# A change to a kernel

A Trainium2 kernel in Tile. Each change is traced through the code before it is run; then its result is given, and at the end why.

## The inputs

From the reference program:

~~~python
D_MODEL = 1024
BATCH = 1
SEQ = 512
DEPTH = 2
GRID_W = 64
CTX_LEN = 256
EPS = 1e-6
D_CONV = 256
CONV_GROUPS = 4
CONV_W = 3
D_SGU = 256
SGU_HEADS = 4
SGU_HEAD_DIM = D_SGU // SGU_HEADS
SGU_CHUNK = 128
N_HEADS = 8
N_KV_HEADS = 2
HEAD_DIM = 64
Q_PER_KV = N_HEADS // N_KV_HEADS
D_ATTN = N_HEADS * HEAD_DIM
WINDOW = 128
BLOCK = 128
ROPE_THETA = 10000.0
ROPE_AXIS_DIM = HEAD_DIM // 2
ROPE_FREQS = ROPE_AXIS_DIM // 2
D_MIX = D_CONV + D_SGU + D_ATTN
CONV_END = 3 * D_CONV
SGU_END = CONV_END + 2 * D_SGU
Q_END = SGU_END + D_ATTN
K_END = Q_END + N_KV_HEADS * HEAD_DIM
D_IN = K_END + N_KV_HEADS * HEAD_DIM
N_KEYS = 128
N_EXPERTS = N_KEYS * N_KEYS
PEER_HEADS = 8
PEER_TOPK = 16
PEER_DQ = 256
PEER_DHALF = PEER_DQ // 2
EXPERT_CHUNK = 128
kernel_name = "hybrid_parallel_heads_peer_dit"
_drawn_inputs = setup_inputs
def setup_inputs(seed: int = 0) -> dict:
    key = jax.random.key(seed)
    ks = jax.random.split(key, 24)
    n = jax.random.normal
    f32 = jnp.float32
    return {
        "x": n(ks[0], (BATCH, SEQ, D_MODEL), f32),
        "c": n(ks[1], (BATCH, D_MODEL), f32),
        "ctx": n(ks[2], (BATCH, CTX_LEN, D_MODEL), f32),
        "c_ctx": n(ks[3], (D_MODEL,), f32),
        "w_ada": n(ks[4], (DEPTH, D_MODEL, 6 * D_MODEL), f32) * (0.5 * D_MODEL ** -0.5),
        "b_ada": n(ks[5], (DEPTH, 6 * D_MODEL), f32) * 0.02,
        "norm1_g": 1.0 + 0.05 * n(ks[6], (DEPTH, D_MODEL), f32),
        "norm2_g": 1.0 + 0.05 * n(ks[7], (DEPTH, D_MODEL), f32),
        "w_in": n(ks[8], (DEPTH, D_MODEL, D_IN), f32) * D_MODEL ** -0.5,
        "conv_w": n(ks[9], (DEPTH, CONV_W, D_CONV), f32) * CONV_W ** -0.5,
        "sgu_norm_g": 1.0 + 0.05 * n(ks[10], (DEPTH, D_SGU), f32),
        "sgu_w": n(ks[11], (DEPTH, SGU_HEADS, SGU_CHUNK, SGU_CHUNK), f32) * SGU_CHUNK ** -0.5,
        "sgu_b": 1.0 + 0.1 * n(ks[12], (DEPTH, SGU_HEADS, SGU_CHUNK), f32),
        "attn_sink": 0.5 * n(ks[13], (DEPTH, N_HEADS), f32),
        "mix_norm_g": 1.0 + 0.05 * n(ks[14], (DEPTH, D_MIX), f32),
        "w_out": n(ks[15], (DEPTH, D_MIX, D_MODEL), f32) * D_MIX ** -0.5,
        "peer_wq": n(ks[16], (DEPTH, D_MODEL, PEER_HEADS * PEER_DQ), f32) * D_MODEL ** -0.5,
        "peer_keys": n(ks[17], (DEPTH, PEER_HEADS, 2, N_KEYS, PEER_DHALF), f32) * PEER_DHALF ** -0.5,
        "peer_u": n(ks[18], (DEPTH, N_EXPERTS, D_MODEL), f32) * D_MODEL ** -0.5,
        "peer_v": n(ks[19], (DEPTH, N_EXPERTS, D_MODEL), f32) * 0.5,
        "final_g": 1.0 + 0.05 * n(ks[20], (D_MODEL,), f32),
    }
def setup_inputs(seed=0):
    import zlib
    import numpy as np
    out = dict(_drawn_inputs(seed))
    spreads = {}
    factors = {'sgu_norm_g': 4.586, 'sgu_b': 3.064, 'attn_sink': 8.0}
    for name, (base, spread) in spreads.items():
        noise = np.random.default_rng([zlib.crc32(name.encode()), seed]).standard_normal(out[name].shape)
        drawn = base * np.exp(spread * noise) if base else spread * noise
        out[name] = __import__('jax').numpy.asarray(drawn.astype(out[name].dtype))
    for name, factor in factors.items():
        out[name] = (out[name] * factor).astype(out[name].dtype)
    return out
~~~

## The kernel

This version passes the check below. Parts that the changes do not touch are left out, as marked.

~~~python
import math
from contextlib import ExitStack
import numpy as np
import concourse.bass as bass
import concourse.tile as tile
from concourse import mybir
from concourse._compat import with_exitstack
F32 = mybir.dt.float32
F32R = mybir.dt.float32r
BF = mybir.dt.bfloat16
F16 = mybir.dt.float16
I32 = mybir.dt.int32
U32 = mybir.dt.uint32
AF = mybir.ActivationFunctionType
ALU = mybir.AluOpType
AX = mybir.AxisListType
PSUM = bass.MemoryType.PSUM
DRAM = bass.MemoryType.DRAM
P = 128
D = 1024
K = D // P
L = 512
C = 256
NL = L // P
NCT = C // P
DEPTH = 2
EPS = 1e-6
HEADS = 8
TOPK = 16
NKEYS = 128
NEG = -1e30
RSQ_MAGIC = float(0x5F3759DF)
CAND = [TOPK // (a + 1) for a in range(TOPK)]
OFFS = [sum(CAND[:a]) for a in range(TOPK)]
NCAND = sum(CAND)
GS = 8
GPAD = 1024
RAWB = 7
NGATH = [2, 1]
GT = 16
AHEAD = [76, 53]
AHP = [26, 26]
AHT = [40, 24]
TKP = [32, 0]
TKT = [64, 0]
TKE = [0, 0]
WSC = 4096.0
PWU = [0.5, 0]
PEND = [4, 4]
ADL = 1
ADF = [4, 1]
EARLY = [1, 1, 1]
PC_N1, PC_N2, PC_MIX, PC_SGU, PC_CONV, PC_BADA = 0, 8, 16, 24, 26, 32
PC_COLS = 80
SH1, S1, G1, SH2, S2, G2 = range(6)
@with_exitstack
def kernel_body(ctx: ExitStack, tc: tile.TileContext, a):
    nc = tc.nc
    out = a["out"]
    cpool = ctx.enter_context(tc.tile_pool(name="cpool", bufs=1))
    cur = {}
    tiny = ctx.enter_context(tc.tile_pool(name="tiny", bufs=2))
    hpool = ctx.enter_context(tc.tile_pool(name="hpool", bufs=1))
    psum = ctx.enter_context(tc.tile_pool(name="psum", bufs=2, space=PSUM))
    dram = ctx.enter_context(tc.tile_pool(name="dram", bufs=1, space=DRAM))
    uid = [0]
    def nm(s):
        uid[0] += 1
        return f"{s}_{uid[0]}"
    def T(pool, shape, dt, tag, bufs=None):
        kw = {} if bufs is None else {"bufs": bufs}
        return pool.tile(shape, dt, name=nm(tag), tag=tag, **kw)
    def ps_mm(shape=(P, 512)):
        return T(psum, list(shape), F32, "mm")
    def ps_sc(shape=(P, 1024)):
        return T(psum, list(shape), F32, "sc")
    def ps_tp(shape=(P, 512)):
        return T(psum, list(shape), F32, "tp")
    def const(name, shape, dt=F32, eng=None):
        t = cpool.tile(shape, dt, name="c_" + name)
        (eng or nc.gpsimd).dma_start(t, a[name])
        return t
    x_l = cpool.tile([P, K, L], F32, name="x_l")
    x_c = cpool.tile([P, K, C], F32, name="x_c")
    cc = const("cc", [P, K, 2], eng=nc.sync)
    comb = const("comb", [4, 2], eng=nc.sync)
    nc.gpsimd.dma_start(x_c, a["ctx"])
    for k in range(0, K, 4):
        nc.gpsimd.dma_start(x_l[:, k:k + 4], a["x"][:, k:k + 4])
    ident = const("ident", [P, P])
    pcol = cpool.tile([P, DEPTH, PC_COLS], F32, name="pcol")
    nc.gpsimd.dma_start(pcol, a["pcol"])
    fg = const("final_g", [P, K])
    rot = const("rot", [P, P])
    iota = const("iota", [P, P])
    offc = const("offc", [P, 2, TOPK])
    nsink = const("sink", [P, DEPTH, HEADS])
    mask_b = cpool.tile([P, 2, P], BF, name="mask_b")
    with tc.tile_pool(name="mload", bufs=1) as mload:
        mask_f = mload.tile([P, 2, P], F32, name="mask_f")
        nc.gpsimd.dma_start(mask_f, a["mask"])
        nc.vector.tensor_copy(mask_b, mask_f)
    ident_b = cpool.tile([P, P], BF, name="ident_b")
    nc.vector.tensor_copy(ident_b, ident)
    ident_r = cpool.tile([P, P], F32R, name="ident_r")
    nc.vector.tensor_copy(ident_r, ident)
    ones = cpool.tile([P, 2], F32, name="ones")
    nc.vector.memset(ones, 1.0)
    sil4 = cpool.tile([P, K, 4], F32, name="sil4")
    nc.vector.memset(sil4, 0.0)
    sil = sil4[:, :, 0:2]
    nc.scalar.activation(sil, cc, AF.Silu)
    cs = cpool.tile([P, K, 4], F32R, name="cs")
    nc.vector.tensor_copy(cs[:, :, 0:2], sil)
    nc.vector.tensor_tensor(cs[:, :, 2:4], sil, cs[:, :, 0:2].bitcast(F32), op=ALU.subtract)
    mods = cpool.tile([P, DEPTH, 48, 2], F32, name="mods")
    modA = cpool.tile([P, DEPTH, 2, K, 2], F32, name="modA")
    def mcol(l, part, k, s):
        return mods[:, l, part * K + k, s:s + 1]
    def load_split(src, shape=(P, K, P)):
        raw = T(cur["raw"], list(shape), F32, "raw")
        nc.sync.dma_start(raw, src)
        hi = T(cur["raw"], list(shape), F32R, "whi", bufs=cur["wb"])
        lo = T(cur["raw"], list(shape), F32R, "wlo", bufs=cur["wb"])
        nc.scalar.activation(hi, raw, AF.Copy)
        nc.vector.tensor_tensor(lo, raw, hi.bitcast(F32), op=ALU.subtract)
        return hi, lo
    def ada_q(st, l, part, hf, q):
        if q == 0:
            st["ps"] = ps_sc([4, 1024])[:, 0:512]
        ps = st["ps"]
        src = a["w_ada"][l, 2 * part + hf, q]
        if l == 0 and part in (SH1, S1) and q % 2 == 0:
            raw = T(cur["raw"], [P, 2, 512], F32, "raw")
            nc.sync.dma_start(raw, src)
            ops = [(sil4, raw)]
        else:
            ops = [(cs, w) for w in load_split(src, (P, 2, 512))]
        for j, (c_, w) in enumerate(ops):
            for kk in range(2):
                nc.tensor.matmul(ps, c_[:, 2 * q + kk], w[:, kk], start=(q == 0 and kk == 0 and j == 0),
                                 stop=(q == 3 and kk == 1 and j == len(ops) - 1))
        if q == 3:
            ada_fin(ps, l, part, hf)
    def ada_fin(ps, l, part, hf):
        row = T(tiny, [4, 512], F32, "ada_r")
        nc.scalar.activation(row, ps, AF.Copy)
        pc = ps_tp([P, 4, 2])
        for q in range(4):
# ... lines 150 to 159 left out
    def ada(l, parts):
        steps = []
        for p in parts:
            for hf in range(2):
                st = {}
                steps += [(lambda st=st, p=p, hf=hf, q=q: ada_q(st, l, p, hf, q)) for q in range(4)]
        return steps
    def rsqrt(dst, src, inv_n, n):
        v = T(tiny, [P, n], F32, "rq_v")
# ... lines 169 to 171 left out
        nc.vector.tensor_scalar(v, src, inv_n, EPS, op0=ALU.mult, op1=ALU.add)
        nc.vector.tensor_scalar(i1, v.bitcast(I32), 1, None, op0=ALU.logical_shift_right)
        nc.vector.tensor_scalar(i2, i1, -1.0, RSQ_MAGIC, op0=ALU.mult, op1=ALU.add)
        y = i2.bitcast(F32)
        for it in range(3):
# ... lines 177 to 181 left out
    def bcast_rows(dst, rstd_col, nt):
        for it in range(nt):
            nc.tensor.matmul(dst[:, it * P:(it + 1) * P], rstd_col(it).to_broadcast([P, P]), ident,
                             start=True, stop=True)
    def stat(st, acc, k, sl, tmp):
        xk = st["x"][:, k, sl]
        if k == 0:
            nc.scalar.activation(acc, xk, AF.Square)
        else:
            sq = tmp()
            nc.scalar.activation(sq, xk, AF.Square)
            nc.vector.tensor_tensor(acc, acc, sq, op=ALU.add)
    def stat_end(st, acc, t0, nt):
        ps = ps_tp([P, nt, 2])
        for it in range(nt):
            nc.tensor.matmul(ps[:, it], acc[:, it * P:(it + 1) * P], ones, start=True, stop=True)
        if st.get("rstd") is None:
            st["rstd"] = T(tiny, [P, st["nt"]], F32, "rstd_" + st["n"])
        rsqrt(st["rstd"][:, t0:t0 + nt], ps[:, :, 0], 1.0 / D, nt)
    def rows(st):
        rb = ps_mm([P, st["T"]])
        rstd, st["rstd"] = st["rstd"], None
        bcast_rows(rb, lambda it: rstd[:, it:it + 1], st["nt"])
        return rb
    def xr_tile(T_):
        return T(cur["np"], [P, 512], F32, "xr", bufs=cur["nb"])[:, :T_]
    def norm_split(st, l, j, pre=None):
        n, T_, s = st["n"], st["T"], st["m"]
        rb = rows(st) if pre is None else None
        hi = T(st["hp"], [P, K, T_], F32R, "hi_" + n)
        lo = T(st["hp"], [P, K, T_], F32R, "lo_" + n)
        for k in range(K):
            A = modA[:, l, j, k, s:s + 1]
            B = mcol(l, SH1 if j == 0 else SH2, k, s)
            if pre is None:
                xr = xr_tile(T_)
                nc.vector.scalar_tensor_tensor(xr, st["x"][:, k], A, rb, op0=ALU.mult, op1=ALU.mult)
# ... lines 219 to 221 left out
            nc.vector.scalar_tensor_tensor(lo[:, k], xr, B, hi[:, k].bitcast(F32), op0=ALU.add, op1=ALU.subtract)
        return hi, lo
    def norm_pre(st, dst):
        acc = dst[:, 0]
        for k in range(K):
            stat(st, acc, k, slice(0, st["T"]), lambda: xr_tile(st["T"]))
        stat_end(st, acc, 0, st["nt"])
    def norm_xr(st, l, dst):
        rb = rows(st)
        for k in range(K):
            nc.vector.scalar_tensor_tensor(dst[:, k], st["x"][:, k], modA[:, l, 0, k, st["m"]:st["m"] + 1], rb,
                                           op0=ALU.mult, op1=ALU.mult)
    def proj(w, h):
        (whi, wlo), (hhi, hlo) = w, h
        T_ = hhi.shape[2]
        ps = ps_mm([P, T_])
        for k in range(K):
            nc.tensor.matmul(ps, whi[:, k], hhi[:, k], start=(k == 0), stop=False)
            nc.tensor.matmul(ps, whi[:, k], hlo[:, k], start=False, stop=False)
            nc.tensor.matmul(ps, wlo[:, k], hhi[:, k], start=False, stop=(k == K - 1))
        return ps
    def proj_tok(src, h):
        hhi, hlo = h
        nt = hhi.shape[2] // P
        ps = ps_sc([P, nt, 256])
        for it in range(nt):
            sl = slice(it * P, (it + 1) * P)
            for q in range(2):
                whi, wlo = src[q]
                for k in range(4):
# ... lines 252 to 254 left out
                    nc.tensor.matmul(ps[:, it], hlo[:, kk, sl], whi[:, k], start=False, stop=(kk == K - 1))
        return ps
    st_l = {"n": "l", "T": L, "nt": NL, "x": x_l, "m": 0, "hp": hpool}
    st_c = {"n": "c", "T": C, "nt": NCT, "x": x_c, "m": 1}
    def layer(l):
        last = l == DEPTH - 1
        los = ExitStack()
        G = {}
        H2 = []
        gp = los.enter_context(tc.tile_pool(name=nm("gpool"), bufs=1))
        G["p"] = gp
        G["E"] = gp.tile([P, NGATH[l], P], I32, name=nm("E"))
        G["WC"] = gp.tile([P, NGATH[l], P], F32, name=nm("WC"))
        for it in range(NGATH[l]):
            G["ht", it] = T(gp, [P, D], F32, f"ht{it}")
            G["dots", it] = gp.tile([P, P], F32, name=nm("dots"))
            G["wg", it] = gp.tile([P, P], F32, name=nm("wg"))
            G["dst", it] = (x_c, 1, it) if not last else (x_l, 0, NL - NGATH[l] + it)
        def to_tok(h, g0, t0, n):
            hi, lo = h
            for it in range(n):
                sl = slice((t0 + it) * P, (t0 + it + 1) * P)
                for hf in range(2):
                    ps = ps_tp()
                    for k in range(4):
                        k_ = 4 * hf + k
                        nc.tensor.matmul(ps[:, k * P:(k + 1) * P], hi[:, k_, sl], ident_r, start=True, stop=False)
                        nc.tensor.matmul(ps[:, k * P:(k + 1) * P], lo[:, k_, sl], ident_r, start=False, stop=True)
                    nc.scalar.activation(G["ht", g0 + it][:, hf * 512:(hf + 1) * 512], ps, AF.Copy)
        def picks(II, JJ, W, sl):
            nc.vector.scalar_tensor_tensor(G["E"], II[:, sl].rearrange("p t h k -> p t (h k)"), float(NKEYS),
                                           JJ[:, sl].rearrange("p t h k -> p t (h k)"), op0=ALU.mult, op1=ALU.add)
            nc.vector.tensor_copy(G["WC"], W[:, sl].rearrange("p t h k -> p t (h k)"))
        G["to_tok"], G["picks"] = to_tok, picks
        with ExitStack() as es:
            rawp = es.enter_context(tc.tile_pool(name=nm("raw"), bufs=4 + l))
            cur.update(raw=rawp, wb=2 + l)
            mp = es.enter_context(tc.tile_pool(name=nm("mix"), bufs=1))
            wk = es.enter_context(tc.tile_pool(name=nm("mixw"), bufs=2))
            cmix = ExitStack()
            cp = cmix.enter_context(tc.tile_pool(name=nm("cmix"), bufs=1))
            st_c["hp"] = cp
            cur.update(np=wk, nb=2)
            full = [st_l] if last else [st_c, st_l]
            both = [st_c, st_l]
            q, kk, vt, y, vz = {}, {}, {}, {}, {}
            for st in both:
                n, T_, nt = st["n"], st["T"], st["nt"]
                kk[n] = mp.tile([P, T_], F32, name=nm("kk"))
                vt[n] = mp.tile([P, nt, P], F32, name=nm("vt"))
            for st in full:
                n, T_, nt = st["n"], st["T"], st["nt"]
                pool = mp if n == "l" else cp
                q[n] = pool.tile([P, 4, T_], F32, name=nm("q"))
                y[n] = pool.tile([P, K, T_], F32, name=nm("y"))
                vz[n] = pool.tile([P, nt, 256], F32, name=nm("vz"))
            H = {}
# ... lines 312 to 325 left out
            cos = mp.tile([P, L], F32, name=nm("cos"))
            nc.sync.dma_start(cos, a["cos"])
            sin = mp.tile([P, L], F32, name=nm("sin"))
            nc.sync.dma_start(sin, a["sin"])
            sguw = mp.tile([P, 4, P], F32, name=nm("sguw"))
            nc.sync.dma_start(sguw, a["sgu_w"][l])
            sgub = mp.tile([P, 2, P], F32, name=nm("sgub"))
            nc.sync.dma_start(sgub, a["sgu_b"][l])
            def rope(dst, ps):
                xs = T(wk, [P, L], F32, "rx", bufs=1)
                nc.scalar.activation(xs, ps, AF.Copy)
                pr = ps_tp([P, L])
                nc.tensor.matmul(pr, rot, xs, start=True, stop=True)
                t1 = T(wk, [P, L + 2], F32, "t2")[:, :L]
                nc.vector.tensor_tensor(t1, pr, sin, op=ALU.mult)
                nc.vector.tensor_tensor(dst, xs, cos, op=ALU.mult)
                nc.vector.tensor_tensor(dst, dst, t1, op=ALU.add)
            def put(st, blk, w):
# ... lines 344 to 349 left out
                elif blk == 15:
                    ps = proj(w, h)
                    vf = T(wk, [P, L], F32, "rx", bufs=1)[:, :T_]
                    nc.scalar.activation(vf, ps, AF.Copy)
                    pt = ps_tp([P, nt, P])
                    for it in range(nt):
                        nc.tensor.transpose(pt[:, it], vf[:, it * P:(it + 1) * P], ident)
                    nc.scalar.activation(vt[n], pt, AF.Copy)
                else:
                    ps = proj(w, h)
                    if blk == 14 or 10 <= blk <= 13:
# ... lines 361 to 363 left out
                        else:
                            nc.scalar.activation(dst, ps, AF.Copy)
                    elif blk in (6, 7):
                        nc.scalar.activation(y[n][:, blk - 4], ps, AF.Gelu_apprx_tanh)
                    else:
                        if blk < 4:
                            nc.scalar.activation(y[n][:, blk], ps, AF.Copy)
                        else:
                            do_conv(st, blk - 4, ps)
            def do_conv(st, b, ps):
                n, T_ = st["n"], st["T"]
                z = T(wk, [P, L + 2], F32, "t2")[:, :T_ + 2]
                nc.vector.memset(z[:, 0:1], 0.0)
                nc.vector.memset(z[:, T_ + 1:T_ + 2], 0.0)
                nc.vector.tensor_tensor(z[:, 1:T_ + 1], y[n][:, 2 + b], ps, op=ALU.mult)
                w = [pcol[:, l, PC_CONV + 2 * j + b:PC_CONV + 2 * j + b + 1] for j in range(3)]
                t = T(wk, [P, L + 2], F32, "t2")[:, :T_]
                nc.vector.tensor_scalar(t, z[:, 0:T_], w[0], None, op0=ALU.mult)
                nc.vector.scalar_tensor_tensor(t, z[:, 1:T_ + 1], w[1], t, op0=ALU.mult, op1=ALU.add)
                nc.vector.scalar_tensor_tensor(t, z[:, 2:T_ + 2], w[2], t, op0=ALU.mult, op1=ALU.add)
                nc.vector.tensor_tensor(y[n][:, b], t, y[n][:, b], op=ALU.mult)
# ... lines 385 to 410 left out
            def do_attn(st, n_, m):
# ... lines 412 to 454 left out
                for s in range(2):
                    pv_ = Ps[s][:, base - 128:640]
                    nc.vector.tensor_scalar(pv_, pv_, ri[:, s:s + 1], None, op0=ALU.mult)
                    pt = T(wk, [P, 640], F32, "pt")
                    nb = len(blocks)
                    for j0 in range(0, nb, 4):
                        j1 = min(nb, j0 + 4)
                        tp = ps_tp()
                        for j in range(j0, j1):
                            c0 = blocks[j][0]
                            nc.tensor.transpose(tp[:, (j - j0) * P:(j - j0 + 1) * P], Ps[s][:, c0:c0 + P], ident)
                        nc.scalar.activation(pt[:, j0 * P:j1 * P], tp[:, :(j1 - j0) * P], AF.Copy)
                    for j in range(nb):
                        nc.tensor.matmul(pv[s * 64:(s + 1) * 64, :], blocks[j][1][:, s * 64:(s + 1) * 64],
                                         pt[:, j * P:(j + 1) * P], start=(j == 0), stop=(j == nb - 1),
                                         skip_group_check=True)
                nc.scalar.activation(y[n][:, 4 + m, qs], pv, AF.Copy)
                if n_ == st["nt"] - 1:
                    merge_stat(st, m)
            nsk = T(tiny, [P, HEADS], F32, "nsk")
            nc.vector.tensor_scalar(nsk, nsink[:, l], -1.0, None, op0=ALU.mult)
            def group_norm(st, ks, acc):
                n, T_, nt = st["n"], st["T"], st["nt"]
                hi, lo = st["Y"]
                ps = ps_tp([P, nt, 2])
                for it in range(nt):
                    nc.tensor.matmul(ps[:, it], acc[:, it * P:(it + 1) * P], ones, start=True, stop=True)
                rstd = T(tiny, [P, nt], F32, "rstdg_" + n)
                rsqrt(rstd, ps[:, :, 0], 1.0 / (P * len(ks)), nt)
                rb = ps_mm([P, T_])
                bcast_rows(rb, lambda it: rstd[:, it:it + 1], nt)
                for k in ks:
                    xr = y[n][:, k]
                    nc.vector.tensor_tensor(xr, xr, rb, op=ALU.mult)
                    gc = pcol[:, l, PC_MIX + k:PC_MIX + k + 1]
                    nc.scalar.activation(hi[:, k], xr, AF.Copy, scale=gc)
                    nc.vector.scalar_tensor_tensor(lo[:, k], xr, gc, hi[:, k].bitcast(F32), op0=ALU.mult,
                                                   op1=ALU.subtract)
            def merge_start(st):
                n, T_, y_ = st["n"], st["T"], y[st["n"]]
                st["Y"] = [T(st["hp"], [P, K, T_], F32R, s + n) for s in ("hi_", "lo_")]
                sq = vz[n].rearrange("p n c -> p (n c)")
                for ks in ([0, 1], [2, 3]):
                    for j, k in enumerate(ks):
                        nc.scalar.activation(sq[:, j * T_:(j + 1) * T_], y_[:, k], AF.Square)
                    nc.vector.tensor_tensor(sq[:, :T_], sq[:, :T_], sq[:, T_:2 * T_], op=ALU.add)
                    group_norm(st, ks, sq[:, :T_])
            def merge_stat(st, m):
                n = st["n"]
                nc.scalar.activation(q[n][:, m], y[n][:, 4 + m], AF.Square)
                if m:
                    nc.vector.tensor_tensor(q[n][:, 0], q[n][:, 0], q[n][:, m], op=ALU.add)
                if m == 3:
                    group_norm(st, [4, 5, 6, 7], q[n][:, 0])
            def w_out(st, b):
                ps = proj(load_split(a["w_out"][l, b]), st["Y"])
                xk = st["x"][:, b]
                nc.vector.scalar_tensor_tensor(xk, ps, mcol(l, G1, b, st["m"]), xk, op0=ALU.mult, op1=ALU.add)
                acc = y[st["n"]][:, 0]
                stat(st, acc, b, slice(0, st["T"]), lambda: xr_tile(st["T"]))
                if b == K - 1:
                    stat_end(st, acc, 0, st["nt"])
            late = ada(1, [G1, SH2, S2, G2][ADL:])
            fillers = late if last else ada(0, [G1, SH2, S2, G2]) + ada(1, [SH1, S1] + [G1, SH2, S2, G2][:ADL])
            def fill(n):
                for _ in range(min(n, len(fillers))):
                    fillers.pop(0)()
# ... lines 522 to 532 left out
            fill(99)
            fillers += [lambda: do_sgu(st_l)]
            fillers += [(lambda m=m, n_=n_: do_attn(st_l, n_, m)) for m in range(4) for n_ in range(NL)]
            fillers += [(lambda b=b: w_out(st_l, b)) for b in range(K)]
            fillers += [lambda: H2.append(norm_split(st_l, l, 1))]
            if not last:
                do_sgu(st_c)
# ... lines 540 to 548 left out
                with ExitStack() as ct:
                    tp_ = ct.enter_context(tc.tile_pool(name=nm("ctopk"), bufs=1))
# ... lines 551 to 554 left out
                    W, II, JJ = [tp_.tile([P, NCT, HEADS, TOPK], F32, name=nm("wij")) for _ in range(3)]
                    topk(l, st_c, hc, W, II, JJ, tp_, 1, lambda hp: fill(1), EARLY[0])
                    picks(II, JJ, W, slice(0, NCT))
            fill(99)
# ... lines 559 to 562 left out
    def topk(l, st, h_, W, II, JJ, pool, nb, hook, early):
        n, T_, nt = st["n"], st["T"], st["nt"]
        SV = pool.tile([P, nt, HEADS, 2, TOPK], F32, name=nm("SV"))
        SIF = pool.tile([P, nt, HEADS, 2, TOPK], F32, name=nm("SIF"))
        FV = pool.tile([P, nt, HEADS, TOPK], F32, name=nm("FV"))
        N1 = TOPK - 1
        def top16(src, w, vals, idx):
            rep = T(pool, [P, P], F32, "rep", bufs=2)[:, :w]
            nc.vector.max(vals[:, 0:8], src)
            nc.vector.match_replace(rep, vals[:, 0:8], src, NEG)
            nc.vector.max(vals[:, 8:16], rep)
            nc.vector.max_index(idx[:, 0:8], vals[:, 0:8], src)
            nc.vector.max_index(idx[:, 8:16], vals[:, 8:16], rep)
        def t3(tag, dt=F32):
            return T(pool, [P, nt, TOPK], dt, tag, bufs=2)
        def head_top(h):
            cand = T(pool, [P, nt, NCAND], F32, "cand", bufs=2)
# ... lines 580 to 598 left out
            def stair(x, thr, d, res):
                nc.vector.tensor_tensor(ge, x.unsqueeze(3).to_broadcast(sh),
                                        thr.unsqueeze(1).unsqueeze(1).to_broadcast(sh), op=ALU.is_ge)
                nc.vector.tensor_tensor(ge, ge, d.unsqueeze(2).to_broadcast(sh), op=ALU.mult)
                nc.vector.tensor_reduce(res, ge, axis=AX.X, op=ALU.add)
# ... lines 604 to 607 left out
            oi = t3("oi", I32)
            nc.vector.tensor_scalar(oi, xi, 63, None, op0=ALU.bitwise_and)
            of = t3("of")
            nc.vector.tensor_copy(of, oi)
# ... lines 612 to 617 left out
        for hp in range(2 * HEADS):
            h, p = divmod(hp, 2)
            key = T(pool, [P, P], F32, "key", bufs=1 + nb)
            nc.sync.dma_start(key, a["keys"][l, hp])
            ps = proj(load_split(a["wq"][l, hp]), h_)
            qT = T(pool, [P, T_], F32, "qT", bufs=1 + nb)
            nc.scalar.activation(qT, ps, AF.Copy)
            pt = ps_tp([P, nt, P])
            for it in range(nt):
                nc.tensor.matmul(pt[:, it], qT[:, it * P:(it + 1) * P], key, start=True, stop=True)
            ss = T(pool, [P, nt, P], F32, "ss", bufs=1 + nb)
            nc.scalar.activation(ss, pt, AF.Copy)
            if early:
                hook(hp)
# ... lines 632 to 638 left out
                hook(hp)
        nc.vector.tensor_tensor(W, FV, FV[:, :, :, 0:1].to_broadcast([P, nt, HEADS, TOPK]), op=ALU.subtract)
        nc.scalar.activation(W, W, AF.Exp)
        sm = T(tiny, [P, nt, HEADS], F32, "g_sm")
        nc.vector.tensor_reduce(sm, W, axis=AX.X, op=ALU.add)
        nc.vector.reciprocal(sm, sm)
        nc.vector.tensor_tensor(W, W, sm.unsqueeze(3).to_broadcast([P, nt, HEADS, TOPK]), op=ALU.mult)
    gd = dram.tile([P, L * NKEYS + GPAD], F32, name="gd")
    gv = gd[:, :L * NKEYS].rearrange("p (b i t) -> p b i t", i=NKEYS, t=GT)
    ad = dram.tile([max(AHEAD), P, L], F32, name="ad")
    def peer(l, last, G, h_):
        e0 = l * NKEYS * NKEYS
        with ExitStack() as es:
            cur["raw"] = es.enter_context(tc.tile_pool(name=nm("raw"), bufs=RAWB))
            cur["wb"] = 3
            ng_ = NGATH[l]
            TD = L - ng_ * P if last else L
            td = TD // P
            order = {}
            for i in range(NKEYS):
                if (i + 1) * AHEAD[l] // NKEYS > i * AHEAD[l] // NKEYS:
                    order[i] = len(order)
            spilled = sorted(order)
            def u_phase(i):
                ps = proj(load_split(a["u_t"][l, i]), (h_[0][:, :, :TD], h_[1][:, :, :TD]))
                t = T(cur["st"], [P, L], F32, "a")[:, :TD]
                nc.scalar.activation(t, ps, AF.Gelu_apprx_tanh)
                if i in order:
                    nc.sync.dma_start(ad[order[i], :, :TD], t)
                    return None
                return t
            jobs = []
            def gather(tab, it, k):
                g = T(cur["raw"], [P, D], F32, "raw")
                nc.gpsimd.indirect_dma_start(out=g, out_offset=None, in_=tab, in_offset=bass.IndirectOffsetOnAxis(
                    ap=G["E"][:, it, k:k + 1], axis=0), element_offset=e0 * D)
                return g
            def u_job(it, k):
                g = gather(a["u_n"], it, k)
                nc.vector.scalar_tensor_tensor(g, g, 1.0, G["ht", it], op0=ALU.mult, op1=ALU.mult,
                                               accum_out=G["dots", it][:, k:k + 1])
                if k == P - 1:
                    nc.scalar.activation(G["wg", it], G["dots", it], AF.Gelu_apprx_tanh)
                    nc.vector.tensor_tensor(G["wg", it], G["wg", it], G["WC"][:, it], op=ALU.mult)
            def v_job(it, k):
                g = gather(a["v_n"], it, k)
                if k == 0:
                    G["acc", it] = T(G["p"], [P, D], F32, f"ht{it}")
                    nc.vector.tensor_scalar(G["acc", it], g, G["wg", it][:, k:k + 1], None, op0=ALU.mult)
                else:
                    nc.vector.scalar_tensor_tensor(G["acc", it], g, G["wg", it][:, k:k + 1], G["acc", it], op0=ALU.mult,
                                                   op1=ALU.add)
                if k == P - 1:
                    xd, ms, ct = G["dst", it]
                    for hf in range(2):
                        ps = ps_tp()
                        for q in range(4):
                            kk = 4 * hf + q
                            nc.tensor.transpose(ps[:, q * P:(q + 1) * P], G["acc", it][:, kk * P:(kk + 1) * P], ident)
                        for q in range(4):
                            kk = 4 * hf + q
                            xk = xd[:, kk, ct * P:(ct + 1) * P]
                            nc.vector.scalar_tensor_tensor(xk, ps[:, q * P:(q + 1) * P], mcol(l, G2, kk, ms), xk,
                                                           op0=ALU.mult, op1=ALU.add)
                    st = st_l if last else st_c
                    acc = T(cur["st"], [P, L], F32, "a")[:, :P]
                    for kk in range(K):
                        stat(st, acc, kk, slice(ct * P, (ct + 1) * P),
                             lambda: T(cur["st"], [P, L], F32, "a")[:, :P])
                    stat_end(st, acc, ct, 1)
            for it in range(ng_):
                jobs += [(u_job, it, k) for k in range(P)]
            for it in range(ng_):
                jobs += [(v_job, it, k) for k in range(P)]
            done = [0]
            def tick(n):
                for f, it, k in jobs[done[0]:done[0] + max(n, 0)]:
                    f(it, k)
                    done[0] += 1
            nxt = [0]
            def upto(nu, nt):
                while nxt[0] < min(nu, AHEAD[l]):
                    u_phase(spilled[nxt[0]])
                    nxt[0] += 1
                tick(nt - done[0])
            with ExitStack() as es1:
                mid = es1.enter_context(tc.tile_pool(name=nm("mid"), bufs=1))
                cur["st"] = es1.enter_context(tc.tile_pool(name=nm("spill"), bufs=3))
                W, II, JJ = [mid.tile([P, NL, HEADS, TOPK], F32, name=nm("wij")) for _ in range(3)]
                def hook(hp):
                    upto(AHP[l] * (hp + 1) // (2 * HEADS), TKP[l] * (hp + 1) // (2 * HEADS))
                with ExitStack() as es2:
                    tp_ = es2.enter_context(tc.tile_pool(name=nm("topk"), bufs=1))
                    if last:
                        G["to_tok"](h_, 0, td, ng_)
                    topk(l, st_l, h_, W, II, JJ, tp_, 2, hook, EARLY[1 + l])
                    if last:
                        G["picks"](II, JJ, W, slice(td, NL))
                with ExitStack() as es2:
                    tw = es2.enter_context(tc.tile_pool(name=nm("gw"), bufs=2))
                    iota16 = T(tw, [P, P, GT], F16, "iota16", bufs=1)
                    nc.vector.tensor_copy(iota16, iota.unsqueeze(2).to_broadcast([P, P, GT]))
                    for it in range(td):
                        pt = ps_tp([P, 3, P])
                        for j, src in enumerate((II, JJ, W)):
                            nc.tensor.transpose(pt[:, j], src[:, it].rearrange("p h k -> p (h k)"), ident)
                        ij = T(tw, [P, 2, P], F16, "ij")
                        nc.scalar.activation(ij, pt[:, 0:2], AF.Copy)
                        wt = T(tw, [P, P], F32, "wt")
                        nc.scalar.activation(wt, pt[:, 2], AF.Copy, scale=WSC)
                        wh = T(tw, [P, 2, P], F16, "wh")
                        nc.scalar.activation(wh[:, 0], wt, AF.Copy)
                        nc.vector.tensor_tensor(wh[:, 1], wt, wh[:, 0], op=ALU.subtract)
                        for tb in range(P // GT):
                            sl = slice(tb * GT, (tb + 1) * GT)
                            sh = [P, P, GT]
                            def bc(x):
                                return x.unsqueeze(1).to_broadcast(sh)
                            oj = T(tw, sh, F16, "oj")
                            oi = T(tw, sh, F16, "oi", bufs=1)
                            nc.vector.tensor_tensor(oj, iota16, bc(ij[:, 1, sl]), op=ALU.is_equal)
                            nc.vector.tensor_tensor(oi, iota16, bc(ij[:, 0, sl]), op=ALU.is_equal)
                            wo = []
                            for q in range(2):
                                o = T(tw, sh, F16, f"wo{q}")
                                nc.vector.tensor_tensor(o, oi, bc(wh[:, q, sl]), op=ALU.mult)
                                wo.append(o)
                            gs = T(tw, [P, NKEYS, GT], F32, "gs")
                            for t4 in range(0, GT, 4):
                                ps = ps_sc([P, 2, 512])[:, 0].rearrange("p (t i) -> p t i", t=4)
                                for u in range(4):
                                    t = t4 + u
                                    for q in range(2):
                                        nc.tensor.matmul(ps[:, u], oj[:, :, t], wo[q][:, :, t], start=(q == 0),
                                                         stop=(q == 1))
                                nc.scalar.activation(gs[:, :, t4:t4 + 4].rearrange("p i t -> p t i"), ps, AF.Copy,
                                                     scale=1.0 / WSC)
                            nc.sync.dma_start(gv[:, it * (P // GT) + tb], gs)
                            ntb = td * (P // GT)
                            j = it * (P // GT) + tb + 1
                            upto(AHP[l] + AHT[l] * j // ntb, TKP[l] + TKT[l] * min(j, ntb - TKE[l]) // (ntb - TKE[l]))
                    upto(NKEYS, 0)
            with ExitStack() as es2:
                vp = es2.enter_context(tc.tile_pool(name=nm("vp"), bufs=2))
                cur["st"] = es2.enter_context(tc.tile_pool(name=nm("stash"), bufs=4))
                ng = NKEYS // GS
                nstep = (NKEYS - AHEAD[l]) * PWU[l] + NKEYS - PEND[l]
                rest = len(jobs) - done[0]
                step = [0]
                def pace(w):
                    step[0] += w
                    tick(max(0, min(rest, int(rest * step[0] / nstep)) - (rest - (len(jobs) - done[0]))))
                for g in range(ng):
                    ws = [None] * GS
                    gt = None
                    for c in sorted(range(GS), key=lambda c: g == 0 and g * GS + c in order):
                        i = g * GS + c
                        if gt is None:
                            gt = T(vp, [P, L // GT, GS, GT], F32, "gt", bufs=1)[:, :TD // GT]
                            nc.sync.dma_start(gt, gv[:, :TD // GT, g * GS:g * GS + GS, :])
                        if i in order:
                            A = T(cur["st"], [P, L], F32, "a")[:, :TD]
                            nc.sync.dma_start(A, ad[order[i], :, :TD])
                        else:
                            A = u_phase(i)
                        v3 = A.rearrange("p (b t) -> p b t", t=GT)
                        nc.vector.tensor_tensor(v3, v3, gt[:, :, c, :], op=ALU.mult)
                        hi = T(vp, [P, L], F32R, "ahi", bufs=GS + 2)[:, :TD]
                        lo = T(vp, [P, L], F32R, "alo", bufs=GS + 2)[:, :TD]
                        nc.scalar.activation(hi, A, AF.Copy)
                        nc.vector.tensor_tensor(lo, A, hi.bitcast(F32), op=ALU.subtract)
                        ws[c] = (hi, lo)
                        if i not in order:
                            pace(PWU[l])
                    for db in range(K):
                        vh, vl = load_split(a["v_b"][l, g, db], (P, GS, P))
                        ps = ps_sc([P, 2, 512])[:, 0, :TD]
                        for c in range(GS):
                            wh, wl = ws[c]
                            nc.tensor.matmul(ps, vh[:, c], wh, start=(c == 0), stop=False)
                            nc.tensor.matmul(ps, vh[:, c], wl, start=False, stop=False)
                            nc.tensor.matmul(ps, vl[:, c], wh, start=False, stop=(c == GS - 1))
                        nc.vector.scalar_tensor_tensor(x_l[:, db, :TD], ps, mcol(l, G2, db, 0), x_l[:, db, :TD], op0=ALU.mult,
                                                       op1=ALU.add)
                        if g == ng - 1:
                            if db == 0:
                                acc = T(vp, [P, L // GT, GS, GT], F32, "gt", bufs=1).rearrange("p b c t -> p (b c t)")[:, :TD]
                            stat(st_l, acc, db, slice(0, TD), lambda: T(cur["st"], [P, L], F32, "a")[:, :TD])
                            if db == K - 1:
                                stat_end(st_l, acc, 0, td)
                        pace(1)
    for l in range(DEPTH):
        layer(l)
    o = T(hpool, [P, K, L], F32, "hi_l")
    rb = rows(st_l)
    for k in range(K):
        nc.vector.scalar_tensor_tensor(o[:, k], x_l[:, k], fg[:, k:k + 1], rb, op0=ALU.mult, op1=ALU.mult)
        nc.sync.dma_start(out[:, k], o[:, k])
def _heads_perm():
    idx = []
    for m in range(4):
        for h in (m, m + 4):
            idx += list(range(h * 64, (h + 1) * 64))
    return np.array(idx)
def _consts():
    f = np.float32
    rows = L // 64
    row = np.repeat(np.arange(rows), 64).astype(f)
    col = np.tile(np.arange(64), rows).astype(f)
    inv = np.power(f(10000.0), -np.arange(16, dtype=f) / f(16)).astype(f)
    ar = row[:, None] * inv[None, :]
    ac = col[:, None] * inv[None, :]
    ang = np.concatenate([ar, ar, ac, ac], axis=-1).astype(f)
    cos = np.tile(np.cos(ang).astype(f).T, (2, 1))
    sin = np.tile(np.sin(ang).astype(f).T, (2, 1))
    rot = np.zeros((P, P), f)
    for b in range(0, P, 32):
        for j in range(16):
            rot[b + 16 + j, b + j] = -1.0
            rot[b + j, b + 16 + j] = 1.0
    i = np.arange(P)
    mask = np.zeros((P, 2, P), f)
    mask[:, 0][i[None, :] < i[:, None]] = NEG
    mask[:, 1][i[None, :] > i[:, None]] = NEG
    offc = np.zeros((P, 2, TOPK), f)
    offc[:, 0] = np.array(OFFS, f)
    offc[:, 1, 1:] = np.diff(np.array(OFFS, f))
    return {
        "ident": np.eye(P, dtype=f), "rot": rot, "cos": cos, "sin": sin, "mask": mask,
        "iota": np.broadcast_to(i.astype(f), (P, P)), "offc": offc,
        "comb": np.concatenate([np.eye(2, dtype=f), np.eye(2, dtype=f)], axis=0),
    }
def _blocks(w, nb):
    d = w.shape[0]
    return w.reshape(d, K, P, nb, P).transpose(0, 3, 2, 1, 4)
def _cols(v):
    return v.reshape(v.shape[0], -1, P).transpose(2, 0, 1)
def _layout(inp):
    n = {k: np.asarray(v) for k, v in inp.items()}
    r = {}
    r["x"] = n["x"][0].T.reshape(K, P, L).transpose(1, 0, 2)
    r["ctx"] = n["ctx"][0].T.reshape(K, P, C).transpose(1, 0, 2)
    r["cc"] = np.stack([n["c"][0].reshape(K, P).T, n["c_ctx"].reshape(K, P).T], axis=2)
    r["w_ada"] = n["w_ada"].reshape(DEPTH, 4, 2, P, 12, 512).transpose(0, 4, 1, 3, 2, 5)
    hp = _heads_perm()
    win = np.concatenate([n["w_in"][:, :, :1280], n["w_in"][:, :, 1280:1792][:, :, hp], n["w_in"][:, :, 1792:]], axis=2)
    r["w_in"] = _blocks(win, 16)
    r["w_sv"] = win[:, :, 1024:1280].reshape(DEPTH, 2, 4, P, 256).transpose(0, 1, 3, 2, 4)
    wout = np.concatenate([n["w_out"][:, :512], n["w_out"][:, 512:][:, hp]], axis=1)
    r["w_out"] = _blocks(wout, 8)
    r["wq"] = _blocks(n["peer_wq"], 16)
    r["keys"] = n["peer_keys"].reshape(DEPTH, 16, P, P).transpose(0, 1, 3, 2)
    r["u_t"] = n["peer_u"].reshape(DEPTH, NKEYS, P, K, P).transpose(0, 1, 4, 3, 2)
    r["u_n"] = n["peer_u"].reshape(DEPTH * NKEYS * NKEYS, D)
    r["v_b"] = n["peer_v"].reshape(DEPTH, NKEYS // GS, GS, P, K, P).transpose(0, 1, 4, 3, 2, 5)
    r["v_n"] = n["peer_v"].reshape(DEPTH * NKEYS * NKEYS, D)
    mg = np.concatenate([n["mix_norm_g"][:, :512], n["mix_norm_g"][:, 512:][:, hp]], axis=1)
    conv = n["conv_w"].reshape(DEPTH, 3, 2, P).transpose(3, 0, 1, 2).reshape(P, DEPTH, 6)
    r["pcol"] = np.concatenate([_cols(n["norm1_g"]), _cols(n["norm2_g"]), _cols(mg), _cols(n["sgu_norm_g"]), conv,
                                _cols(n["b_ada"])], axis=2)
    r["final_g"] = n["final_g"].reshape(K, P).T
    r["sgu_w"] = n["sgu_w"].transpose(0, 3, 1, 2)
    b = n["sgu_b"].reshape(DEPTH, 2, 2, 1, P)
    r["sgu_b"] = np.broadcast_to(b, (DEPTH, 2, 2, 64, P)).transpose(0, 2, 3, 1, 4).reshape(DEPTH, P, 2, P)
    r["sink"] = np.broadcast_to(n["attn_sink"][None], (P, DEPTH, HEADS))
    r.update(_consts())
    return {k: np.ascontiguousarray(v) for k, v in r.items()}
def kernel(**inputs):
    import concourse.bacc as _bacc
    import concourse.tile as _tile
    from concourse.bass_utils import run_bass_kernel_spmd as _run
    nc = _bacc.Bacc("TRN2", target_bir_lowering=False, num_devices=1)
    arrays, args = {}, {}
    for name, arr in _layout(inputs).items():
        arrays[f"in_{name}_dram"] = arr
        args[name] = nc.dram_tensor(f"in_{name}_dram", arr.shape, mybir.dt.from_np(arr.dtype), kind="ExternalInput").ap()
    args["out"] = nc.dram_tensor("out_0_dram", (P, K, L), F32, kind="ExternalOutput").ap()
# ... lines 916 to 918 left out
    o = np.asarray(r.results[0]["out_0_dram"])
    return np.ascontiguousarray(o.transpose(2, 1, 0).reshape(1, L, D))
~~~

## The check

Each version is built for the chip and then run in the instruction-level simulator with its race detector on. The run must end, and the outputs must be finite and agree with the reference within bounds. A version can fail by a data race, a semaphore race, a deadlock, NaN or inf, wrong values, a read of memory that it has not written, or a refusal by the build. The simulator fills memory that was never written with NaN and refuses most reads of bytes that still belong to an earlier tile. Tile gives a tile its slot at its first write; tiles of one tag take their slots in the order in which the code first writes them, while other ready work may be reordered; a deadlock over slots is found when the kernel is built. The race detector takes semaphore waits and drains, with what follows from them, as order. Queue order serves between TensorE's matmuls and transposes, except in the row-tile case below; on another engine it does not order a compute instruction's write after an earlier compute instruction's read, whatever the distance. It also counts as data races, when nothing orders them, two engines on one PSUM bank and 32-partition quadrant, reads included; two matmuls from different row tiles of one tiling mode into one bank and quadrant; and two Pool instructions in which different Q7 cores both read or both write the same 16 partitions, the cores being counted from each operand's start partition. A wait on an engine's compute instruction covers its earlier compute instructions. Most reads of SBUF or PSUM bytes last written under another tensor's name are refused, padding included.

## Change 1, to the kernel above

~~~diff
--- before.py
+++ after.py
@@ -721,6 +721,10 @@
                     u_phase(spilled[nxt[0]])
                     nxt[0] += 1
                 tick(nt - done[0])
+            gtp = es.enter_context(tc.tile_pool(name=nm("gtp"), bufs=1))
+            def gt_tile():
+                return T(gtp, [P, L // GT, GS, GT], F32, "gt", bufs=1)
+            gt = gt_tile()
             with ExitStack() as es1:
                 mid = es1.enter_context(tc.tile_pool(name=nm("mid"), bufs=1))
                 cur["st"] = es1.enter_context(tc.tile_pool(name=nm("spill"), bufs=3))
@@ -774,6 +778,7 @@
                                 nc.scalar.activation(gs[:, :, t4:t4 + 4].rearrange("p i t -> p t i"), ps, AF.Copy,
                                                      scale=1.0 / WSC)
                             nc.sync.dma_start(gv[:, it * (P // GT) + tb], gs)
+                            nc.scalar.activation(gt[:, it * (P // GT) + tb], gs[:, 0:GS], AF.Copy)
                             ntb = td * (P // GT)
                             j = it * (P // GT) + tb + 1
                             upto(AHP[l] + AHT[l] * j // ntb, TKP[l] + TKT[l] * min(j, ntb - TKE[l]) // (ntb - TKE[l]))
@@ -790,19 +795,18 @@
                     tick(max(0, min(rest, int(rest * step[0] / nstep)) - (rest - (len(jobs) - done[0]))))
                 for g in range(ng):
                     ws = [None] * GS
-                    gt = None
+                    if g:
+                        gt = gt_tile()
+                        nc.sync.dma_start(gt[:, :TD // GT], gv[:, :TD // GT, g * GS:(g + 1) * GS, :])
                     for c in sorted(range(GS), key=lambda c: g == 0 and g * GS + c in order):
                         i = g * GS + c
-                        if gt is None:
-                            gt = T(vp, [P, L // GT, GS, GT], F32, "gt", bufs=1)[:, :TD // GT]
-                            nc.sync.dma_start(gt, gv[:, :TD // GT, g * GS:g * GS + GS, :])
                         if i in order:
                             A = T(cur["st"], [P, L], F32, "a")[:, :TD]
                             nc.sync.dma_start(A, ad[order[i], :, :TD])
                         else:
                             A = u_phase(i)
                         v3 = A.rearrange("p (b t) -> p b t", t=GT)
-                        nc.vector.tensor_tensor(v3, v3, gt[:, :, c, :], op=ALU.mult)
+                        nc.vector.tensor_tensor(v3, v3, gt[:, :TD // GT, c, :], op=ALU.mult)
                         hi = T(vp, [P, L], F32R, "ahi", bufs=GS + 2)[:, :TD]
                         lo = T(vp, [P, L], F32R, "alo", bufs=GS + 2)[:, :TD]
                         nc.scalar.activation(hi, A, AF.Copy)
@@ -822,7 +826,7 @@
                                                        op1=ALU.add)
                         if g == ng - 1:
                             if db == 0:
-                                acc = T(vp, [P, L // GT, GS, GT], F32, "gt", bufs=1).rearrange("p b c t -> p (b c t)")[:, :TD]
+                                acc = gt_tile().rearrange("p b c t -> p (b c t)")[:, :TD]
                             stat(st_l, acc, db, slice(0, TD), lambda: T(cur["st"], [P, L], F32, "a")[:, :TD])
                             if db == K - 1:
                                 stat_end(st_l, acc, 0, td)
~~~

### Trace

1. The hunks.
- Hunk 1: a new SBUF pool `gtp` (bufs=1) on `es`, opened before `mid`, `spill`, `topk` and `gw`. `gt_tile()` gives tag "gt", shape [128, 32, 8, 16] F32. A first tile is declared.
- Hunk 2: a ScalarE copy of `gs[:, 0:GS]` into `gt[:, it*8+tb]`, after the DMA of `gs` to `gv`.
- Hunk 3: group 0 no longer loads `gt`; groups 1 to 15 load a new tile at the top of the trip. The `:TD // GT` slice moves to the uses.
- Hunk 4: the statistics tile `acc` comes from `gtp` and no longer from `vp`.

2. The new copy. `gs` is [P, NKEYS, GT], so `gs[:, 0:8]` is [128, 8, 16] F32, and `gt[:, b]` is [128, 8, 16] F32. Both lie in SBUF from partition 0, a legal pair for ScalarE. Is `gs` complete? The activations for t4 = 0, 4, 8, 12 write all 128 keys × 16 tokens before the copy in program order. The copy's neighbours on ScalarE are the t4 = 12 write of `gs` (read after write) and the first write of the next `gs` tile, in the other slot of `gw`. All are tracked tiles, and Tile places the waits. The DMA to `gv` only reads `gs`, as the copy does. A `gs` slot is released after both readers.

3. Coverage and values.
- Layer 0: TD = 512, td = 4; b = it*8+tb runs 0, 1, …, 17 (it=2, tb=1), …, 31. Group 0 reads `gt[:, :32, c, :]`, all of it written.
- Layer 1: TD = 512 − 128 = 384, td = 3; b runs 0 to 23, and the read is `gt[:, :24, c, :]`. Blocks 24 to 31 stay unwritten and unread.
- The old load for g = 0 took `gv[:, b, 0:8, :]`, which holds `gs[:, 0:8]` of block b, so the numbers are identical.

4. Slot order of tag "gt" with one slot. The first tile is written in the gating loop and last read by the eight multiplies of g = 0. The g = 1 load waits on those, and they need only `A` tiles and `gt`. The removed block carried the wait of the g = 0 load on the `gv` stores; loads g = 1 … 15 keep theirs through the tracked DRAM tile `gd`. At g = 15, db = 0, `acc` takes the slot after the multiplies for c = 0 … 7, which come earlier in the code. `stat` writes `acc` with Square at k = 0 before any read. Writes follow code order, and no cycle forms.

5. Name binding. `gt` is a local of `peer`, assigned before the loops and rebound at g ≥ 1. The pool `gtp` closes with `es`, after `vp`, so pool nesting holds.

6. Space: `gtp` holds 32·8·16·4 = 16384 bytes per partition for the whole of `peer`. In the last phase it replaces the same tag in `vp`, which leaves that phase unchanged. The top-k and gating phases grow by 16 KiB. Does the gating phase still fit? The Trainium skill, "SBUF — State Buffer", gives 224 KiB active per partition and about 208 KiB after the 16 KiB descriptor scratch: 212992 bytes.

7. Pools alive through all of `peer`, layer 0, with tiles rounded up to 32 bytes.
- `cpool`: x_l 16384, x_c 8192, cc 64, comb 32, ident 512, pcol 640, fg 32, rot 512, iota 512, offc 128, sink 64, mask_b 512, ident_b 256, ident_r 512, ones 32, sil4 128, cs 128, mods 768, modA 256: 29664.
- `tiny`, printed tags, two slots each: ada_r 4096, g_sm 256, six tags of 64 (rq_v, rstd_l, rstd_c, nsk, rstdg_l, rstdg_c) 384: 4736. The tiles `i1`, `i2` and others of `rsqrt` are declared in lines left out and are not counted.
- `hpool`: hi_l and lo_l, 32768.
- `gpool`: E 1024, WC 1024, ht0 and ht1 8192, dots and wg 2048: 12288. `G["ht", it]` and `G["acc", it]` reuse the tags ht0 and ht1.
- `raw`: "raw" 7·4096, "whi" 3·4096, "wlo" 3·4096: 53248.
- Sum: 132704.

The call of `peer` is left out. `gpool` is alive, since `peer` allocates from `G["p"]`.

8. Gating phase.
- `mid`: 3·2048 = 6144.
- `spill`: 3·2048 = 6144.
- `gw`: iota16 4096, ij 1024, wt 1024, wh 1024, oj 8192, oi 4096, wo0 8192, wo1 8192, gs 2·8192 = 16384: 52224.
- Before the change: 132704 + 12288 + 52224 = 197216.
- With `gtp`: 197216 + 16384 = 213600 bytes.

Against 212992 this is 608 bytes over, before the uncounted tiny tiles, which only add. The old total left 15776 bytes free, less than the new pool needs.

9. Cross-check on the last phase, the same size in both versions. `vp`: ahi 10·2048, alo 10·2048, gt 16384, giving 57344; `stash` 8192. The total is 132704 + 65536 = 198240, under the limit, as a passing version requires. It does not bound the limit more tightly than the skill's figure does.

10. Top-k phase: qT 6144, ss 6144, key 1536, SV and SIF 8192, FV 2048, rep 1024, cand 2·800 (NCAND = 50), plus tiles of `head_top` that are left out. The printed part is about 26.7 KB against the 52224 of `gw`, so gating is the peak among printed lines.

11. Layer 1: `gpool` is 6144 bytes smaller, giving 207456 with `gtp`, inside the limit. Only layer 0 overflows.

12. Could `gt` avoid overlapping `gw`? Its first write is inside the gating loop, beside live `gs`, `oj` and `wo` tiles, and it is held until g = 0. Late slot assignment does not shorten that overlap. Every "raw", "whi" and "wlo" tag is in use in the same loop through `upto`.

13. Weighing. Dataflow, coverage and slot order close in steps 2 to 5; the riskiest new read, `gt[:, :TD // GT, c, :]` at g = 0, is closed by the copy over b = 0 … td·8−1. The one fault found is SBUF space in the gating phase of layer 0: at least 213600 bytes against about 212992. It does not depend on the schedule and is met at build time, before any run. The margin is only 608 bytes plus the uncounted tiles, and the limit is stated as approximate, so a pass stays possible. The forecast is a refusal by the build for lack of space.

Verdict before the run: the build refuses it (chance of passing: 27 in 100).

### Result

The version was refused by the build.

~~~text
ValueError: Not enough space for pool "gw_1767" with 51 kb per partition, max_allocated=0 in MemoryType.SB. There was 49.5 kb per partition left
  Pool allocated at kernel.py:742
  line 921, in kernel: kernel_body(tc, args)
~~~

## Trying a fix

Step 8 found it: the 51 kb of `gw_1767` are its 52224 bytes, and layer 0 has 49.5 kb left beside the 16384-byte `gtp`. About 1.5 kb must go while `gt` lives; one slot of `oj` frees 4096 bytes and keeps the copy.

~~~diff
--- before.py
+++ after.py
@@ -759,5 +759,5 @@
                             def bc(x):
                                 return x.unsqueeze(1).to_broadcast(sh)
-                            oj = T(tw, sh, F16, "oj")
+                            oj = T(tw, sh, F16, "oj", bufs=1)
                             oi = T(tw, sh, F16, "oi", bufs=1)
                             nc.vector.tensor_tensor(oj, iota16, bc(ij[:, 1, sl]), op=ALU.is_equal)
~~~

`gw` falls to 48128 bytes, 47 kb, against 49.5 kb, so about 2.5 kb stay free. The last phase keeps its old total, and layer 1 has a smaller `gpool`. The next `oj` now waits for the matmuls that read the previous one; these depend only on earlier writes, so no slot cycle is expected. The remaining risk is an unseen fault in the new `gt` order, which the refusal hid. Chance of passing: 88 in 100.

The patched version passed the check.

The pass confirms that one slot of `oj` frees enough: `gw` takes 48128 bytes. It confirms the new `gt` order as the simulator saw it; the patched version was not run on a chip. The patch cures the fault for the check and keeps the whole change. It gives up overlap: a new `oj` waits for the matmuls on the previous one, also in layer 1, where space was not short. One slot for `wo0` would free as many bytes.

## Why change 1 failed

The rule comes from the message: a pool must fit in the SBUF left beside the pools still open. Before the change, tag "gt" lived in `vp`, opened only after `mid`, `spill` and `gw` had closed, so its bytes never stood beside those of `gw`. Opening `gtp` on `es` removed that protection for the whole of `peer`.

On a chip. The build refuses this version, so no program exists and nothing reaches a chip.

The trace in hindsight. The trace reached the real cause; step 8 decided it.

One clause of step 2 is false: in code order the copy is not followed on ScalarE by the first write of the next `gs` tile, because `upto` runs a `u_phase` in between, with the `hi` copy of `load_split` and the Gelu. This has no bearing on the space count. Step 10's figure is also low: it omits `oi` and `of`, which the printed lines of `head_top` declare through `t3`. Each has two slots of 256 bytes, together 1024, so the printed part is about 27.7 KB; gating stays the peak.

The 608 bytes were a lower bound on an overflow of about 1.5 kb. The other 900-odd bytes lie in tiles left uncounted or in the approximate limit. Steps 7 and 10 rested on left-out lines, among them those of `rsqrt` and `head_top`, and step 11 on the same partial sum. The refusal settles step 13's doubt about the thin margin. The patched version keeps the copy into `gt` and passes, which agrees with the coverage and slot order of steps 3 and 4. It does not test step 11, since `gw` is smaller in layer 1 too; the message does bear that step out, because the 49.5 kb left in layer 0 and the 6144 bytes that `gpool` saves make about 55.5 kb in layer 1, against 51 kb.

To carry over. When a tile moves to a pool that opens earlier or closes later, add its bytes to every phase in which that pool is open and compare the largest phase, bufs times tile size per tag, with the about 208 KiB usable per partition. Tiles not counted make such a sum a lower bound.
